# Two-layer transformer step: gated pooling, sliding-window attention, memory attention, convolutional FFN

A Trainium2 kernel in Tile, and a series of changes to it. Each change is traced through the code, then its result is given.

The 1088 token columns (1024 prompt, 64 sample) are held feature-major in three chunks of 384, 384 and 320, each as a high part `xh` and a low part `xl`. Weights pass through the three `stage` slots, are split the same way into the five `wtile` slots, and `mm3` adds three products per block in PSUM. Attention, gating and the feed-forward part run as static loops in which transposes and products of one token tile or hidden block are interleaved with projections of the next. The vector and scalar engines read PSUM out, and the GpSimd engine takes SBUF-only elementwise work. The framework derives the semaphores from tracked reads and writes, and a pool slot changes hands only when every access to its former tile is done.

## The inputs

The reference program's inputs, by name, type and shape:

~~~text
x_prompt: float32 [1, 1024, 1024]
x_sample: float32 [8, 8, 1024]
cache_pool: float32 [1, 8, 15, 512]
cache_swa_k: float32 [1, 8, 128, 4, 64]
cache_swa_v: float32 [1, 8, 128, 4, 64]
cache_mem_k: float32 [2, 8, 256, 4, 128]
cache_mem_v: float32 [2, 8, 256, 4, 128]
cache_ffn_conv: float32 [2, 8, 2, 2816]
mem_prompt: float32 [1, 256, 1024]
ln_mix: float32 [2, 1024]
ln_mem: float32 [2, 1024]
ln_memkv: float32 [2, 1024]
ln_ffn: float32 [2, 1024]
ab_w_in: float32 [1, 1024, 1536]
ab_v_gain: float32 [1, 512]
ab_w_s: float32 [1, 4, 128, 128]
ab_b_s: float32 [1, 4, 128]
ab_pool_w: float32 [1, 4, 128, 128]
ab_pool_scale: float32 [1, 512]
ab_w_out: float32 [1, 1024, 1024]
c_w_qkv: float32 [1, 1024, 1536]
c_q_gain: float32 [1, 64]
c_k_gain: float32 [1, 64]
c_sinks: float32 [1, 16]
c_w_o: float32 [1, 1024, 1024]
m_w_q: float32 [2, 1024, 512]
m_w_kv: float32 [2, 1024, 1024]
m_q_gain: float32 [2, 128]
m_k_gain: float32 [2, 128]
m_w_o: float32 [2, 512, 1024]
f_w_up: float32 [2, 1024, 5632]
f_conv_w: float32 [2, 3, 2816]
f_conv_b: float32 [2, 2816]
f_w_down: float32 [2, 2816, 1024]
~~~

## The kernel

This version passes the check below. Parts that the changes do not touch are left out, as marked.

~~~python
from contextlib import ExitStack
import numpy as np
import concourse.bass as bass
import concourse.tile as tile
from concourse import mybir
from concourse._compat import with_exitstack
F32 = mybir.dt.float32
F32R = mybir.dt.float32r
AF = mybir.ActivationFunctionType
ALU = mybir.AluOpType
AX = mybir.AxisListType
PSUM = bass.MemoryType.PSUM
EPS = 1e-6
D = 1024
KB = 8
DFF = 2816
HB = 22
CHS = [(0, 384), (384, 384), (768, 320)]
NT = 9
NEG = -1.0e30
C_BAND = 0
C_SMASK = 256
C_HMASK = 392
C_CNT = 396
C_SB = 460
C_TRIL = 460
C_COS = 588
C_SIN = 732
C_SEL = 876
C_SM = 1004
C_ID = 1006
C_END = 1134
# ... lines 33 to 67 left out
):
    nc = tc.nc
    V, S, P, T = nc.vector, nc.scalar, nc.gpsimd, nc.tensor
    mm = T.matmul
    def pool(name, bufs=1, **kw):
        return tc.tile_pool(name=name, bufs=bufs, reuse_waits="tile", **kw)
# ... lines 74 to 80 left out
    def f(ap):
        return ap.bitcast(F32)
    def psA():
        return pa.tile([128, 512], F32, tag="a", name="psa")
    def psB():
        return pb.tile([128, 512], F32, tag="b", name="psb")
    def stage():
        return wp.tile([128, 1024], F32, tag="st", name="st", bufs=3)
    def wtile():
        return wp.tile([128, 2, 1024], F32R, tag="w", name="w", bufs=5)
    def tmp():
        return tp.tile([128, 384], F32, tag="t", name="t", bufs=5)
    def small(tag="s", w=8, bufs=12):
        return sm.tile([128, w], F32, tag=tag, name=tag, bufs=bufs)
    cst = cp.tile([128, C_SB], F32, name="cst")
    idt = cp.tile([128, 128], F32, name="idt")
    nc.sync.dma_start(out=idt, in_=consts[:, C_ID:C_ID + 128])
    epst = cp.tile([128, 1], F32, name="epst")
    V.memset(epst, EPS)
    warm = cp.tile([128, 1], F32, name="warm")
    S.activation(warm, epst, AF.Copy)
    ones = cp.tile([128, 128], F32, name="ones")
    V.memset(ones, 1.0)
    mhalf = cp.tile([128, 8], F32, name="mhalf")
    V.memset(mhalf, -0.5)
    def tr(out, in_, rows=128):
        T.transpose(out, in_, idt[:rows, :rows])
    xh = [xp.tile([128, KB, n], F32R, name=f"xh{c}") for c, (_, n) in enumerate(CHS)]
    xl = [xp.tile([128, KB, n], F32R, name=f"xl{c}") for c, (_, n) in enumerate(CHS)]
    gmt = cp.tile([128, 16], F32, name="gmt")
    vec = cp.tile([128, 234], F32, name="vec")
    snk = cp.tile([128, 16], F32, name="snk")
    nsnk = cp.tile([128, 16], F32, name="nsnk")
    snks = cp.tile([128, 2], F32, name="snks")
    nsnks = cp.tile([128, 2], F32, name="nsnks")
# ... lines 116 to 123 left out
    def load_mix_gain():
        st = stage()
        nc.scalar.dma_start(out=st[0:16, 0:128], in_=ln_mix.rearrange("l (k p) -> (l k) p", p=128))
        ps = psB()
        tr(ps[:, 0:16], st[0:16, 0:128], 16)
        V.tensor_copy(gmt, ps[:, 0:16])
    def load_vectors():
# ... lines 131 to 161 left out
        for two in range(2):
            V.memset(gcol[64 * two:64 * two + 16, :], 1.0)
    def split_w(st, shape, gain, eng=None):
        if gain is not None:
            v = st.rearrange("p (k m) -> p k m", k=shape[0])
            P.tensor_tensor(out=v, in0=v, in1=gain.unsqueeze(2).to_broadcast([128, shape[0], shape[1]]), op=ALU.mult)
        w = wtile()
        S.activation(w[:, 0, :], st, AF.Copy)
        (eng or P).tensor_tensor(out=w[:, 1, :], in0=st, in1=f(w[:, 0, :]), op=ALU.subtract)
        return w
    def load_cols(src, c0, gain=None, k=KB, eng=None):
        st = stage()
        m = 1024 // k
        nc.sync.dma_start(out=st.rearrange("p (k m) -> p k m", k=k),
                          in_=src[:, c0:c0 + m].rearrange("(k p) m -> p k m", p=128))
        w = split_w(st, (k, m), gain, eng)
        return w.rearrange("p s (k m) -> p s k m", k=k)
    def load_rows(src, r, c0, gain=None):
        st = stage()
        nc.sync.dma_start(out=st.rearrange("p (k m) -> p k m", k=2),
                          in_=src[r * 256:r * 256 + 256, c0:c0 + 512].rearrange("(k p) m -> p k m", p=128))
        w = split_w(st, (2, 512), gain, V if r % 2 else P)
        return w.rearrange("p s (k m) -> p s k m", k=2)
    def mm3(out, ah, al, bh, bl, first, last):
        mm(out, lhsT=ah, rhs=bh, start=first, stop=False)
        mm(out, lhsT=ah, rhs=bl, start=False, stop=False)
        mm(out, lhsT=al, rhs=bh, start=False, stop=last)
    def proj_fm(w, c):
        n = CHS[c][1]
        ps = psA()
        for k in range(KB):
            mm3(ps[:, :n], w[:, 0, k, :], w[:, 1, k, :], xh[c][:, k, :], xl[c][:, k, :], k == 0, k == KB - 1)
        return ps
    def tile_of(t):
        return t // 3, (t % 3) * 128, (128 if t < 8 else 64)
    def proj_tm(ws, t, mid=None):
        c, o, w = tile_of(t)
        ps = psA()
        for k in range(KB):
            wt = ws[k // 2]
            mm3(ps[:w, :], xh[c][:, k, o:o + w], xl[c][:, k, o:o + w], wt[:, 0, k % 2, :], wt[:, 1, k % 2, :],
                k == 0, k == KB - 1)
            if k == 3 and mid:
                mid()
        return ps
    acc = [None] * 3
    def new_acc(c):
        acc[c] = tp.tile([128, CHS[c][1]], F32, tag=f"acc{c}", name=f"acc{c}")
    def split_x(c, m, src, alt=False):
        n = CHS[c][1]
        S.activation(xh[c][:, m, :], src, AF.Copy)
        (P if alt and m % 2 == 0 else V).tensor_tensor(out=xl[c][:, m, :], in0=src, in1=f(xh[c][:, m, :]), op=ALU.subtract)
        if m == 0:
            new_acc(c)
            S.activation(acc[c], src, AF.Square)
        else:
            sq = tmp()
            S.activation(sq[:, :n], src, AF.Square)
            E = P if m % 2 else V
            E.tensor_tensor(out=acc[c], in0=acc[c], in1=sq[:, :n], op=ALU.add)
    def x_update(c, m, ps):
        n = CHS[c][1]
        t1 = tmp()[:, :n]
        V.tensor_tensor(out=t1, in0=ps[:, :n], in1=f(xh[c][:, m, :]), op=ALU.add)
        P.tensor_tensor(out=t1, in0=t1, in1=f(xl[c][:, m, :]), op=ALU.add)
        split_x(c, m, t1)
    def rsq(out, in_, scale):
        w = in_.shape[-1]
        ms = small()
        V.tensor_scalar(ms[:in_.shape[0], :w], in_, scale, EPS, op0=ALU.mult, op1=ALU.add)
        P.tensor_tensor(out=out, in0=ms[:in_.shape[0], :w], in1=mhalf[:in_.shape[0], :w], op=ALU.pow)
    def norm_fm(c, pl):
        n = CHS[c][1]
        ps = psB()
        mm(ps[:, :n], lhsT=ones, rhs=acc[c], start=True, stop=True)
        sd = tmp()[:, :n]
        S.activation(sd, ps[:, :n], AF.Sqrt, bias=epst, scale=1.0 / D)
        rv = pl.tile([128, n], F32, tag=f"rv{c}", name=f"rv{c}")
        V.reciprocal(rv, sd)
        return rv
    def norm_tm(t, tag="r"):
        c, o, w = tile_of(t)
        ps = psB()
        mm(ps[:w, 0:2], lhsT=acc[c][:, o:o + w], rhs=ones[:, 0:2], start=True, stop=True)
        r = small(tag, 1, 3 if tag == "r" else 1)
        rsq(r[:w], ps[:w, 0:1], 1.0 / D)
        return r
    def split_act(pl, src_n, src, tag="s3"):
        t = pl.tile([128, 2, 384], F32R, tag=tag, name=tag)
        S.activation(t[:, 0, :src_n], src, AF.Copy)
        V.tensor_tensor(out=t[:, 1, :src_n], in0=src, in1=f(t[:, 0, :src_n]), op=ALU.subtract)
        return t
    def load_x(t, junk, ring):
        c, o, w = tile_of(t)
        st = ring[:, 1024 * (t % 4):1024 * (t % 4) + 1024]
        if t < 8:
            nc.sync.dma_start(out=st, in_=x_prompt[0, t * 128:t * 128 + 128, :])
        else:
            nc.sync.dma_start(out=st[:64, :], in_=x_sample.rearrange("n t d -> (n t) d"))
        for q in range(2):
            ps = psB().rearrange("p (k t) -> p k t", k=4)[:, :, :w]
            for k in range(4):
                tr(ps[:, k, :], st[:w, (4 * q + k) * 128:(4 * q + k + 1) * 128], w)
            hv = xh[c][:, 4 * q:4 * q + 4, o:o + w]
            S.activation(hv, ps, AF.Copy)
            V.tensor_tensor(out=xl[c][:, 4 * q:4 * q + 4, o:o + w], in0=ps, in1=f(hv), op=ALU.subtract)
        s2 = small()
        for q in range(2):
            j = junk()
            S.activation(j[:w], st[:w, 512 * q:512 * q + 512], AF.Square, accum_out=s2[:w, q:q + 1])
        ss = small(f"ss{t}", 1, 1)
        V.tensor_tensor(out=ss[:w], in0=s2[:w, 0:1], in1=s2[:w, 1:2], op=ALU.add)
        return ss
    def norm_start(c, sst, pl, junk):
# ... lines 276 to 284 left out
        rv = pl.tile([128, n], F32, tag=f"rv{c}", name=f"rv{c}")
# ... lines 286 to 288 left out
    def conv_ctx(l):
        cctx = cp.tile([128, HB, 16], F32, tag="cctx", name="cctx")
        src = cache_ffn_conv[l].rearrange("n r d -> (n r) d")
        ps = psB()
        for q in range(3):
            st = stage()
            nw = 1024 if q < 2 else 768
            nc.sync.dma_start(out=st[:16, :nw], in_=src[:, 1024 * q:1024 * q + nw])
            for k in range(nw // 128):
                hb = 8 * q + k
                tr(ps[:, 16 * hb:16 * hb + 16], st[:16, 128 * k:128 * k + 128], 16)
        V.tensor_copy(cctx.rearrange("p b r -> p (b r)"), ps[:, 0:352])
        cctxs[l] = cctx
    def mix0():
        w_in = ab_w_in[0]
        with ExitStack() as es:
            bp = es.enter_context(pool("m0"))
            u32 = bp.tile([128, 4, 1088], F32, name="u32")
            b32 = bp.tile([128, 4, 1088], F32, name="b32")
            wst = bp.tile([128, 4, 128], F32, name="wst")
            bd = bp.tile([64, 4, 64], F32, name="bd")
            bsb = bp.tile([128, 4, 128], F32, name="bsb")
            vgb = bp.tile([128, 512], F32, name="vgb")
            def vtile():
                return bp.tile([128, 512], F32, tag="vt", name="vt", bufs=3)
# ... lines 314 to 316 left out
            pwt = wk.tile([128, 2, 4, 128], F32R, name="pwt")
            cpt = wk.tile([128, 4, 128], F32, name="cpt")
            tails = wk.tile([128, 4, 136], F32, name="tails")
# ... lines 320 to 336 left out
            def prep_gate():
# ... lines 338 to 343 left out
                for g in range(4):
                    tr(ps[:, 128 * g:128 * g + 128], st[:, 128 * g:128 * g + 128])
                V.tensor_copy(wst.rearrange("p g i -> p (g i)"), ps)
                V.memset(bd, 0.0)
                for n in range(8):
                    nc.sync.dma_start(out=bd[8 * n:8 * n + 8, :, 8 * n:8 * n + 8], in_=wst[0:8, :, 0:8])
                nc.sync.dma_start(out=bsb, in_=ab_b_s[0].partition_broadcast(128))
                nc.sync.dma_start(out=vgb, in_=ab_v_gain[0].partition_broadcast(128))
            def windows(g):
                pp = pps[g]
                w = 2 << g
                cur = pp
                for i in range(g + 1):
                    k = 1 << i
                    lo = 2 * k - 1
                    nx = wk.tile([128, 1224], F32, tag="ws", name="ws", bufs=2)
                    E = V if i % 2 else P
                    E.tensor_tensor(out=nx[:, lo:1223], in0=cur[:, lo:1223], in1=cur[:, lo - k:1223 - k], op=ALU.add)
                    cur = nx
                V.tensor_tensor(out=cur[:, 15:31], in0=cur[:, 15:31], in1=cst[:, C_CNT + 16 * g:C_CNT + 16 * g + 16], op=ALU.mult)
                po = wk.tile([128, 1224], F32, tag="ws", name="ws", bufs=2)
                V.scalar_tensor_tensor(out=po[:, 0:1024], in0=cur[:, 15:1039], scalar=1.0 / w, in1=pp[:, 15:1039], op0=ALU.mult, op1=ALU.subtract)
                V.scalar_tensor_tensor(out=po[:, 1024:1088].rearrange("p (n t) -> p n t", t=8),
                                       in0=cur[:, 1039:1223].rearrange("p (n r) -> p n r", r=23)[:, :, 15:23], scalar=1.0 / w,
                                       in1=pp[:, 1039:1223].rearrange("p (n r) -> p n r", r=23)[:, :, 15:23], op0=ALU.mult, op1=ALU.subtract)
                V.tensor_copy(tails[:, g, 0:15], pp[:, 1024:1039])
# ... lines 370 to 372 left out
            def pool_mm(g, c):
                if g >= 0:
                    o, n = CHS[c]
                    s3 = split_act(s3p, n, pos[g][:, o:o + n])
                    ps = psB()
                    mm3(ps[:, :n], pwt[:, 0, g, :], pwt[:, 1, g, :], s3[:, 0, :n], s3[:, 1, :n], True, True)
                    S.activation(b32[:, g, o:o + n], ps[:, :n], AF.Copy, scale=p_scale[:, g:g + 1])
            def pu(g):
                if g == 0:
                    load_mix_gain()
                wpp = load_cols(w_in, 1024 + 128 * g, g_mix[0], eng=V if g == 0 else None)
                if g == 0:
                    for t in range(3):
                        sst[t] = load_x(t, vtile, ring)
                wu = load_cols(w_in, 128 * g, g_mix[0])
                pp = wk.tile([128, 1224], F32, tag="pp", name="pp", bufs=1)
                pps[g] = pp
                sv = pp[:, 1039:1223].rearrange("p (n r) -> p n r", r=23)
                for c, (o, n) in enumerate(CHS):
# ... lines 392 to 396 left out
                    else:
                        V.tensor_tensor(out=pp[:, 15 + o:1039], in0=ps[:, :256], in1=rv[c][:, :256], op=ALU.mult)
                        V.tensor_tensor(out=sv[:, :, 15:23], in0=ps[:, 256:320].rearrange("p (n t) -> p n t", t=8),
                                        in1=rv[c][:, 256:320].rearrange("p (n t) -> p n t", t=8), op=ALU.mult)
                    ps = proj_fm(wu, c)
                    if g == 0 and c < 2:
                        for t in range(3 * c + 3, 3 * c + 6):
                            sst[t] = load_x(t, vtile, ring)
                    pool_mm(g - 1, c)
                    t1 = tmp()[:, :n]
                    V.tensor_tensor(out=t1, in0=ps[:, :n], in1=rv[c], op=ALU.mult)
                    S.activation(u32[:, g, o:o + n], t1, AF.Gelu)
# ... lines 409 to 416 left out
            prep_gate()
            wv = [load_rows(w_in, r, 512, g_mix[0][:, 2 * r:2 * r + 2]) for r in range(4)]
            vts = {}
            def v_tile(t):
# ... lines 421 to 437 left out
            def gate(t):
# ... lines 439 to 445 left out
                sg = bp.tile([128, 4, 128], F32, tag="sg", name="sg", bufs=1)
# ... lines 447 to 480 left out
            for i, _ in enumerate(out_proj(src, lambda m: load_cols(ab_w_out[0], 128 * m), sp,
                                           [(g, c) for g in range(4) for c in range(3)])):
                if i == 11:
                    gate(7)
                    gate(8)
    def out_proj(src, loader, sp, order):
        ws = {}
        for g, c in order:
# ... lines 489 to 501 left out
    def head_norm(q, ps, nh, hd, r, view):
        w, n = ps.shape[0], nh * hd
        S.activation(q, ps, AF.Square, scale=r)
        ss = small()
        V.tensor_reduce(out=ss[:w, :nh], in_=q.rearrange("p (h d) -> p h d", h=nh), axis=AX.X, op=ALU.add)
        rs = small()
        rsq(rs[:w, :nh], ss[:w, :nh], 1.0 / hd)
        V.tensor_scalar(rs[:w, :nh], rs[:w, :nh], r, None, op0=ALU.mult)
        if len(view.shape) == 3:
            V.tensor_tensor(out=view, in0=ps.rearrange("p (h d) -> p h d", h=nh),
                            in1=rs[:w, :nh].unsqueeze(2).to_broadcast([w, nh, hd]), op=ALU.mult)
        else:
            a, b = view.shape[1:3]
            V.tensor_tensor(out=view, in0=ps.rearrange("p (a b d) -> p a b d", a=a, b=b),
                            in1=rs[:w, :nh].rearrange("p (a b) -> p a b", a=a).unsqueeze(3).to_broadcast([w, a, b, hd]), op=ALU.mult)
    def mem(l):
        sc = 128.0 ** -0.5
        with ExitStack() as es:
            bp = es.enter_context(pool(f"mem{l}"))
            t2 = es.enter_context(pool(f"mem{l}t2", 4))
            kt = bp.tile([128, 4, 256], F32, name="kt")
            vm = bp.tile([128, 2, 512], F32, name="vm")
            kgb = bp.tile([128, 128], F32, name="kgb")
            nc.sync.dma_start(out=kgb, in_=m_k_gain[l].partition_broadcast(128))
            with ExitStack() as e2:
                mp = e2.enter_context(pool(f"mem{l}kv"))
                mt = mp.tile([128, 2, KB, 256], F32R, name="mt")
                rm = []
                for i in range(2):
                    st = stage()
                    nc.sync.dma_start(out=st, in_=mem_prompt[0, 128 * i:128 * i + 128, :])
                    sqm = mp.tile([128, 1024], F32, tag="sqm", name="sqm")
# ... lines 534 to 538 left out
                    for q in range(2):
                        ps = psB().rearrange("p (k t) -> p k t", k=4)
                        for k in range(4):
                            tr(ps[:, k, :], st[:, (4 * q + k) * 128:(4 * q + k + 1) * 128])
                        for k in range(4):
                            gk = g_memkv[l][:, 4 * q + k:4 * q + k + 1]
                            hv = mt[:, 0, 4 * q + k, 128 * i:128 * i + 128]
                            S.activation(hv, ps[:, k, :], AF.Copy, scale=gk)
                            V.scalar_tensor_tensor(out=mt[:, 1, 4 * q + k, 128 * i:128 * i + 128], in0=ps[:, k, :], scalar=gk, in1=f(hv),
                                                   op0=ALU.mult, op1=ALU.subtract)
                kns = []
                for kv in range(2):
                    ws = [load_rows(m_w_kv[l], r, 512 * kv) for r in range(4)]
                    for i in range(2):
# ... lines 553 to 557 left out
                        if kv == 0:
                            kn = t2.tile([128, 512], F32, tag="t2", name="t2")
                            kv3 = kn.rearrange("p (h d) -> p h d", h=4)
                            head_norm(kn, ps, 4, 128, rm[i], kv3)
                            P.tensor_tensor(out=kv3, in0=kv3, in1=kgb.unsqueeze(1).to_broadcast([128, 4, 128]), op=ALU.mult)
                            nc.sync.dma_start(out=o_mem_k[l, 0, 128 * i:128 * i + 128].rearrange("m h d -> m (h d)"), in_=kn)
                            kns.append(kn)
# ... lines 565 to 567 left out
                for i, kn in enumerate(kns):
                    pt = psB().rearrange("p (h m) -> p h m", h=4)
                    for h in range(4):
                        tr(pt[:, h, :], kn[:, 128 * h:128 * h + 128])
                    S.activation(kt[:, :, 128 * i:128 * i + 128], pt, AF.Copy)
            s3p = es.enter_context(pool(f"mem{l}s3", 8))
            k4 = es.enter_context(pool(f"mem{l}k4", 4))
            qtp = es.enter_context(pool(f"mem{l}qt", 2))
            otf = bp.tile([128, 4, 1088], F32, name="otf")
            def k4t():
                return k4.tile([128, 1024], F32, tag="k4", name="k4")
            wq = [load_rows(m_w_q[l], r, 0, g_mem[l][:, 2 * r:2 * r + 2]) for r in range(4)]
            qn = {}
            qts = {}
            pts = {}
            p4s = {}
            def qproj(t):
                c, o, w = tile_of(t)
                def mid():
                    if t:
                        trq(t - 1)
                    if t in (6, 8):
                        pv((t - 6) // 2)
                ps = proj_tm(wq, t, mid)
                r = norm_tm(t)
                q = t2.tile([128, 512], F32, tag="t2", name="t2")
                head_norm(q[:w], ps[:w], 4, 128, r[:w], q[:w].rearrange("p (h d) -> p h d", h=4))
                qn[t] = q
            def trq(t):
                c, o, w = tile_of(t)
                q = qn.pop(t)
                pt = psB().rearrange("p (h m) -> p h m", h=4)
                for h in range(4):
                    tr(pt[:, h, :w], q[:w, 128 * h:128 * h + 128], w)
                qt = qtp.tile([128, 4, 128], F32, tag="qt", name="qt")
                S.activation(qt[:, :, :w], pt[:, :, :w], AF.Copy, scale=mqg[l])
                qts[t] = qt
# ... lines 605 to 621 left out
            def scores(t):
                qt = qts.pop(t)
                pss = []
                for hh in range(2):
                    ps = psB().rearrange("p (h m) -> p h m", h=2)
                    for j in range(2):
                        mm(ps[:, j, :], lhsT=qt[:, 2 * hh + j, :], rhs=kt[:, 2 * hh + j, :], start=True, stop=True)
                    pss.append(ps)
                p4 = k4t().rearrange("p (h m) -> p h m", h=4)
                softmax(pss, 4, p4)
                p4s[t] = p4
            def trp(t):
                c, o, w = tile_of(t)
                if o == 0:
                    pts[c] = [s3p.tile([128, 2, 384], F32, tag="s3", name="s3") for _ in range(4)]
                p4 = p4s.pop(t)
                for hh in range(2):
                    ps = psB().rearrange("p (h k m) -> p h k m", h=2, k=2)
                    for j in range(2):
                        for kb in range(2):
                            tr(ps[:, j, kb, :], p4[:, 2 * hh + j, 128 * kb:128 * kb + 128])
                    S.activation(pts[c][2 * hh][:, :, o:o + 128], ps[:, 0], AF.Copy)
                    V.tensor_copy(pts[c][2 * hh + 1][:, :, o:o + 128], ps[:, 1])
            def pv(c):
                o, n = CHS[c]
                n = min(n, 1024 - o)
                for h in range(4):
                    ps = psB()
                    for kb in range(2):
                        mm(ps[:, :n], lhsT=vm[:, kb, 128 * h:128 * h + 128], rhs=pts[c][h][:, kb, :n], start=(kb == 0), stop=(kb == 1))
                    S.activation(otf[:, h, o:o + n], ps[:, :n], AF.Copy)
            qm = bp.tile([128, 1024], F32, name="qm")
            P.memset(qm, 0.0)
            def expand_q():
                qt = qts.pop(8)
                diag = qm.rearrange("p (n z) -> p n z", n=8)
                for h in range(4):
                    V.tensor_copy(diag[:, :, 40 * h:40 * h + 8], qt[:, h, 0:64].rearrange("p (n t) -> p n t", t=8))
            def sample_parts(half):
# ... lines 661 to 677 left out
                def score(j):
                    for h in range(4):
                        mm(ps[32 * j:32 * j + 32, 0:256], lhsT=qmv[:, j, h, :], rhs=ktn[j][:, h, :], start=(h == 0), stop=(h == 3))
# ... lines 681 to 692 left out
                p1 = t2.tile([128, 512], F32, tag="t2", name="t2")[:, 0:256].unsqueeze(1)
# ... lines 694 to 700 left out
                pts_ = t2.tile([128, 512], F32, tag="t2", name="t2")
# ... lines 702 to 709 left out
                om = t2.tile([128, 512], F32, tag="t2", name="t2")
                V.tensor_tensor(out=om.rearrange("p (h d) -> p h d", h=4), in0=po.rearrange("p (h d) -> p h d", h=4),
                                in1=cst[:, C_HMASK:C_HMASK + 4].unsqueeze(2).to_broadcast([128, 4, 128]), op=ALU.mult)
                o1 = t2.tile([128, 512], F32, tag="t2", name="t2")
                V.tensor_reduce(out=o1[:, 0:128], in_=om.rearrange("p (h d) -> p d h", h=4), axis=AX.X, op=ALU.add)
                yield
                yield
                pt = psB()
                tr(pt[:, 0:128], o1[:, 0:128])
                o_ = 1024 + 32 * half
                V.tensor_copy(otf[:, :, o_:o_ + 32].rearrange("p h (n t) -> p h n t", t=8),
                              pt[:, 0:128].rearrange("p (n h t) -> p h n t", n=4, h=4))
                yield
            for i in range(NT):
                qproj(i)
                if i:
                    scores(i - 1)
                if i > 1:
                    trp(i - 2)
            def all_samples():
                for half in range(2):
                    yield from sample_parts(half)
            parts = all_samples()
            wo = [load_cols(m_w_o[l], 256 * i, k=4) for i in range(4)]
            trq(8)
            expand_q()
            for j, (hf, c) in enumerate([(0, 0), (1, 0), (0, 1), (1, 1), (0, 2), (1, 2)]):
                o, n = CHS[c]
                if j == 4:
                    for _ in parts:
                        pass
                if hf == 0:
                    sp = [split_act(s3p, n, otf[:, k, o:o + n]) for k in range(4)]
                for m in range(4 * hf, 4 * hf + 4):
# ... lines 744 to 748 left out
                    x_update(c, m, ps)
                    if c == 0 and m == 1:
                        trp(7)
                    elif c == 0 and m == 2:
                        pv(2)
                    else:
                        next(parts, None)
                        next(parts, None)
    def ffn(l, last):
        with ExitStack() as es:
            bp = es.enter_context(pool(f"f{l}"))
            hp = es.enter_context(pool(f"f{l}h", 9))
            gpp = es.enter_context(pool(f"f{l}g", 3))
            x32 = [bp.tile([128, KB, n], F32, name=f"x32_{c}") for c, (_, n) in enumerate(CHS)]
            gtail = bp.tile([128, HB, 18], F32, name="gtail")
            cctx = cctxs[l]
            rv = [None] * 3
            cv_w = conv_v[l]
            hs = {}
            def gu(hb):
                wg = load_cols(f_w_up[l], 128 * hb, g_ffn[l])
                wu = load_cols(f_w_up[l], DFF + 128 * hb, g_ffn[l])
                prev = None
                for c, (o, n) in enumerate(CHS):
                    pg = proj_fm(wg, c)
                    if hb == 0:
                        rv[c] = norm_fm(c, bp)
                    gp = gpp.tile([128, 386], F32, tag="gp", name="gp")
                    if c == 0:
                        V.memset(gp[:, 0:2], 0.0)
                    else:
                        V.tensor_copy(gp[:, 0:2], prev[:, 384:386])
                    prev = gp
                    L = n
                    if c < 2:
                        V.tensor_tensor(out=gp[:, 2:2 + n], in0=pg[:, :n], in1=rv[c], op=ALU.mult)
                    else:
                        L = 336
                        V.tensor_tensor(out=gp[:, 2:258], in0=pg[:, :256], in1=rv[c][:, :256], op=ALU.mult)
                        sv = gp[:, 258:338].rearrange("p (n r) -> p n r", r=10)
                        V.tensor_copy(sv[:, :, 0:2], cctx[:, hb, :].rearrange("p (n r) -> p n r", r=2))
                        V.tensor_tensor(out=sv[:, :, 2:10], in0=pg[:, 256:320].rearrange("p (n t) -> p n t", t=8),
                                        in1=rv[c][:, 256:320].rearrange("p (n t) -> p n t", t=8), op=ALU.mult)
                        V.tensor_copy(gtail[:, hb, 0:2], gp[:, 256:258])
                        V.tensor_copy(gtail[:, hb, 2:18].rearrange("p (n r) -> p n r", r=2), sv[:, :, 8:10])
                    cv = tmp()
                    S.activation(cv[:, :L], gp[:, 2:2 + L], AF.Identity, bias=cv_w[:, 66 + hb:67 + hb], scale=cv_w[:, 44 + hb:45 + hb])
                    V.scalar_tensor_tensor(out=cv[:, :L], in0=gp[:, 1:1 + L], scalar=cv_w[:, 22 + hb:23 + hb], in1=cv[:, :L], op0=ALU.mult, op1=ALU.add)
                    V.scalar_tensor_tensor(out=cv[:, :L], in0=gp[:, 0:L], scalar=cv_w[:, hb:hb + 1], in1=cv[:, :L], op0=ALU.mult, op1=ALU.add)
                    ge = tmp()
                    if c < 2:
                        S.activation(ge[:, :n], cv[:, :n], AF.Gelu)
                    else:
                        S.activation(ge[:, :256], cv[:, :256], AF.Gelu)
                        S.activation(ge[:, 256:320].rearrange("p (n t) -> p n t", t=8),
                                     cv[:, 258:338].rearrange("p (n r) -> p n r", r=10)[:, :, 0:8], AF.Gelu)
                    P.tensor_tensor(out=ge[:, :n], in0=ge[:, :n], in1=rv[c], op=ALU.mult)
                    pu = proj_fm(wu, c)
                    V.tensor_tensor(out=ge[:, :n], in0=ge[:, :n], in1=pu[:, :n], op=ALU.mult)
                    hs[hb, c] = split_act(hp, n, ge[:, :n], "h")
            def load_down(i):
                return [load_rows(f_w_down[l], i, 512 * hf) for hf in range(2)]
            def down(i, wd=None):
                hbs = (2 * i, 2 * i + 1)
                wd = wd or load_down(i)
                fin = i == HB // 2 - 1
                for hf in range(2):
                    for c, (o, n) in enumerate(CHS):
                        for m in range(4 * hf, 4 * hf + 4):
                            ps = psB()
                            mo = 128 * (m % 4)
                            for j, hb in enumerate(hbs):
                                h = hs[hb, c]
                                mm3(ps[:, :n], wd[hf][:, 0, j, mo:mo + 128], wd[hf][:, 1, j, mo:mo + 128],
                                    h[:, 0, :n], h[:, 1, :n], j == 0, j == 1)
                            xm = x32[c][:, m, :]
                            if i == 0:
                                V.tensor_tensor(out=xm, in0=ps[:, :n], in1=f(xh[c][:, m, :]), op=ALU.add)
                                P.tensor_tensor(out=xm, in0=xm, in1=f(xl[c][:, m, :]), op=ALU.add)
                            else:
                                V.tensor_tensor(out=xm, in0=ps[:, :n], in1=xm, op=ALU.add)
                            if fin and not last:
                                split_x(c, m, xm, True)
                        if fin and last and hf:
                            final(c)
            def final(c):
                for t in range(3 * c, 3 * c + 3):
                    _, o, w = tile_of(t)
                    yt = stage()
                    for q in range(2):
                        ps = psB()
                        for k in range(4):
                            tr(ps[:w, 128 * k:128 * k + 128], x32[c][:, 4 * q + k, o:o + w])
                        if q:
                            S.activation(yt[:w, 512:1024], ps[:w], AF.Copy)
                        else:
                            V.tensor_copy(yt[:w, 0:512], ps[:w])
                    if t < 8:
                        nc.sync.dma_start(out=y_prompt[0, 128 * t:128 * t + 128, :], in_=yt)
                    else:
                        nc.sync.dma_start(out=y_sample.rearrange("n t d -> (n t) d"), in_=yt[:64])
            for i in range(HB // 2):
                gu(2 * i)
                if i:
                    down(i - 1)
                gu(2 * i + 1)
            wd = load_down(HB // 2 - 1)
            if not last:
                down(HB // 2 - 1, wd)
            for q in range(3):
                ot = stage()
                nw = 1024 if q < 2 else 768
                for qq in range(0, nw, 512):
                    w_ = min(512, nw - qq)
                    ps = psB()
                    for k in range(w_ // 128):
                        tr(ps[:18, 128 * k:128 * k + 128], gtail[:, 8 * q + qq // 128 + k, :])
                    V.tensor_copy(ot[:18, qq:qq + w_], ps[:18, :w_])
                nc.sync.dma_start(out=o_conv_p[l, 0][:, 1024 * q:1024 * q + nw], in_=ot[0:2, :nw])
                nc.sync.dma_start(out=o_conv_s[l].rearrange("n r d -> (n r) d")[:, 1024 * q:1024 * q + nw], in_=ot[2:18, :nw])
            if last:
                down(HB // 2 - 1, wd)
    def swa():
        sc = 64.0 ** -0.5
        with ExitStack() as es:
            bp = es.enter_context(pool("swa"))
            qo = bp.tile([128, 8, 1088], F32, name="qo")
            if True:
# ... lines 877 to 880 left out
                def k4t():
                    return k4.tile([128, 1088], F32, tag="k4", name="k4")
                kt = kp.tile([128, 2, 1024], F32, name="kts")
                vv = kp.tile([128, 8, 256], F32, name="vv")
                ktn = bp.tile([128, 2, 64], F32, name="ktn")
                vs = bp.tile([64, 256], F32, name="vs")
                kgr = bp.tile([128, 64], F32, name="kgr")
                qgr = bp.tile([128, 16], F32, name="qgr")
                tabs = bp.tile([128, 2, 2, NT * 16], F32, name="tabs")
                nc.sync.dma_start(out=qgr, in_=c_q_gain[0, 0:16].partition_broadcast(128))
                nc.sync.dma_start(out=kgr, in_=c_k_gain[0].partition_broadcast(128))
                for i, gr in enumerate((qgr, kgr)):
                    nc.sync.dma_start(out=tabs[:, i].rearrange("p s d -> p (s d)"), in_=consts[:, C_COS:C_COS + 288])
                    tv = tabs[:, i].rearrange("p s (t d) -> p s t d", d=16)
                    for dst, gs in ((tv[:, 0], gr[:, 0:16]), (tv[:, 1, :, 0:8], gr[:, 8:16]), (tv[:, 1, :, 8:16], gr[:, 0:8])):
                        P.tensor_tensor(out=dst, in0=dst, in1=gs.unsqueeze(1).to_broadcast([128, NT, gs.shape[1]]), op=ALU.mult)
                P.memset(kgr[:, 0:16], 1.0)
                rt = {}
                def rope(gv, t, w, nh, qk):
                    co = tabs[:w, qk, 0, 16 * t:16 * t + 16]
                    si = tabs[:w, qk, 1, 16 * t:16 * t + 16]
                    ra = t2.tile([128, 128], F32, tag="ra", name="ra", bufs=1)
                    rb = t2.tile([128, 128], F32, tag="rb", name="rb", bufs=1)
                    rav = ra[:w, :nh * 16].rearrange("p (h d) -> p h d", h=nh)
                    rbv = rb[:w, :nh * 16].rearrange("p (h d) -> p h d", h=nh)
                    V.tensor_tensor(out=rav, in0=gv[:, :, 0:16], in1=co.unsqueeze(1).to_broadcast([w, nh, 16]), op=ALU.mult)
                    V.tensor_tensor(out=rbv[:, :, 0:8], in0=gv[:, :, 8:16], in1=si[:, 0:8].unsqueeze(1).to_broadcast([w, nh, 8]), op=ALU.mult)
                    V.tensor_tensor(out=rbv[:, :, 8:16], in0=gv[:, :, 0:8], in1=si[:, 8:16].unsqueeze(1).to_broadcast([w, nh, 8]), op=ALU.mult)
                    V.tensor_tensor(out=gv[:, :, 0:16], in0=rav, in1=rbv, op=ALU.add)
                wkv = [load_rows(c_w_qkv[0], r, 1024, g_mix[1][:, 2 * r:2 * r + 2]) for r in range(4)]
                kns = {}
                def kv_tile(t):
# ... lines 913 to 923 left out
                    q = t2.tile([128, 512], F32, tag="pT", name="pT", bufs=4)
# ... lines 925 to 927 left out
                    if t >= 7:
                        qg = t2.tile([128, 512], F32, tag="gq", name="gq", bufs=2)
# ... lines 930 to 937 left out
                def trk(t):
                    c, o, w = tile_of(t)
                    q = kns.pop(t)
                    pt = psB().rearrange("p (g m) -> p g m", g=4)
                    for g in range(2):
                        tr(pt[:, g, :w], q[:w, 128 * g:128 * g + 128], w)
                    dst = kt[:, :, 128 * t:128 * t + 128] if t < 8 else ktn
                    S.activation(dst, pt[:, 0:2, :w], AF.Copy, scale=gcol[:, 1:2])
                def q_tile(wq, t, g, mid):
                    c, o, w = tile_of(t)
                    ps = proj_tm(wq, t, mid)
                    gq = t2.tile([128, 512], F32, tag="gq", name="gq", bufs=2)
                    head_norm(gq[:w], ps[:w], 8, 64, rt[t][:w], gq[:w].rearrange("p (j two d) -> p two j d", two=2, d=64))
                    rope(gq[:w].rearrange("p (h d) -> p h d", d=64), t, w, 8, 0)
                    kns[t] = gq
                def trq(t, g):
                    c, o, w = tile_of(t)
                    gq = kns.pop(t)
                    pt = psB().rearrange("p (j m) -> p j m", j=4)
                    for j in range(4):
                        tr(pt[:, j, :w], gq[:w, 128 * j:128 * j + 128], w)
                    S.activation(qo[:, 4 * g:4 * g + 4, 128 * t:128 * t + w], pt[:, :, :w], AF.Copy, scale=gcol[:, 0:1])
                p4q = {}
                def scores(t, g):
# ... lines 962 to 975 left out
                    for two in range(2):
# ... lines 977 to 989 left out
                        E = P if two else V
# ... lines 991 to 993 left out
                def trp(t, g):
                    p4s = p4q.pop(t)
                    nb = min(t, 1) + 1
                    for two in range(2):
                        for kb in range(nb):
                            pt = psA()
                            for j in range(4):
                                tr(pt[:, 128 * j:128 * j + 128], p4s[two][:, j, 128 * kb:128 * kb + 128])
                            pT = t2.tile([128, 512], F32, tag="pT", name="pT", bufs=4)
                            if kb:
                                S.activation(pT, pt, AF.Copy)
                            else:
                                V.tensor_copy(pT, pt)
                            pTs[two, kb] = pT
                def pv(t, g):
                    nb = min(t, 1) + 1
                    po = psA()
                    for kb in range(nb):
                        for two in range(2):
                            mm(po[64 * two:64 * two + 64, :], lhsT=vv[:, t + 1 - nb + kb, 64 * (2 * g + two):64 * (2 * g + two) + 64],
                               rhs=pTs[two, kb], start=(kb == 0), stop=(kb == nb - 1))
                    S.activation(qo[:, 4 * g:4 * g + 4, 128 * t:128 * t + 128], po.rearrange("p (j m) -> p j m", j=4), AF.Copy)
                def samples():
# ... lines 1017 to 1038 left out
                    qs = t2.tile([128, 512], F32, tag="gq", name="gq", bufs=2).rearrange("p (n h t) -> p n h t", n=8, h=8)
# ... lines 1040 to 1105 left out
                    ob = t2.tile([128, 512], F32, tag="pT", name="pT", bufs=4)
# ... lines 1107 to 1126 left out
                nc.sync.dma_start(out=o_swa_ks[0, :, 0:120], in_=cache_swa_k[0, :, 8:128])
                nc.sync.dma_start(out=o_swa_vs[0, :, 0:120], in_=cache_swa_v[0, :, 8:128])
                seq = [(t, g) for g in range(2) for t in range(NT)]
                wq = None
                for i, (t, g) in enumerate(seq):
                    if t == 0:
                        wq = [load_rows(c_w_qkv[0], r, 512 * g, g_mix[1][:, 2 * r:2 * r + 2]) for r in range(4)]
                    def mid():
                        if i == 0:
                            trk(7)
                        else:
                            trq(*seq[i - 1])
                        if i > 2 and seq[i - 3][0] < 8:
                            pv(*seq[i - 3])
                    q_tile(wq, t, g, mid)
                    if i == 0:
                        trk(8)
                    if i > 1 and seq[i - 2][0] < 8:
                        trp(*seq[i - 2])
                    if i and seq[i - 1][0] < 8:
                        scores(*seq[i - 1])
                trq(8, 1)
                pv(6, 1)
                smp = samples()
                for _ in range(2):
                    next(smp)
                trp(7, 1)
                next(smp)
                pv(7, 1)
                e2.close()
                sp = es.enter_context(pool("swao", 5))
# ... lines 1158 to 1172 left out
_INS = ['x_prompt', 'x_sample', 'cache_pool', 'cache_swa_k', 'cache_swa_v', 'cache_mem_k', 'cache_mem_v',
# ... lines 1174 to 1177 left out
_OUTS = [(1, 1024, 1024), (8, 8, 1024), (1, 1, 15, 512), (1, 8, 15, 512), (1, 8, 8, 512),
         (1, 1, 128, 4, 64), (1, 1, 128, 4, 64), (1, 8, 128, 4, 64), (1, 8, 128, 4, 64),
         (2, 1, 256, 4, 128), (2, 1, 256, 4, 128), (2, 1, 2, 2816), (2, 8, 2, 2816)]
def kernel(**inputs):
# ... lines 1182 to 1185 left out
    for name in _INS + ["consts"]:
        a = np.ascontiguousarray(inputs[name]) if name != "consts" else _shape_consts()
        arrays[f"in_{name}_dram"] = a
        args.append(nc.dram_tensor(f"in_{name}_dram", a.shape, mybir.dt.from_np(a.dtype), kind="ExternalInput").ap())
    for i, shape in enumerate(_OUTS):
        args.append(nc.dram_tensor(f"out_{i}_dram", shape, F32, kind="ExternalOutput").ap())
# ... lines 1192 to 1196 left out
~~~

## The check

Each version is built for the chip and then run in the instruction-level simulator with its race detector on. The run must end, and the outputs must be finite and agree with the reference within bounds. A version can fail by a data race (a PSUM bank conflict among them), a semaphore race, a deadlock, NaN or inf, wrong values, a read of memory that it has not written, or a refusal by the build. The simulator fills memory that was never written with NaN and refuses most reads of bytes that still belong to an earlier tile. Tile gives a tile its slot at its first write; tiles of one tag take their slots in the order in which the code first writes them, while other ready work may be reordered; a deadlock over slots is found when the kernel is built.

## Change 1, to the kernel above

~~~diff
--- before.py
+++ after.py
@@ -251,13 +251,15 @@
         S.activation(t[:, 0, :src_n], src, AF.Copy)
         V.tensor_tensor(out=t[:, 1, :src_n], in0=src, in1=f(t[:, 0, :src_n]), op=ALU.subtract)
         return t
-    def load_x(t, junk, ring):
-        c, o, w = tile_of(t)
+    def fetch_x(t, ring):
         st = ring[:, 1024 * (t % 4):1024 * (t % 4) + 1024]
         if t < 8:
             nc.sync.dma_start(out=st, in_=x_prompt[0, t * 128:t * 128 + 128, :])
         else:
             nc.sync.dma_start(out=st[:64, :], in_=x_sample.rearrange("n t d -> (n t) d"))
+    def load_x(t, junk, ring):
+        c, o, w = tile_of(t)
+        st = ring[:, 1024 * (t % 4):1024 * (t % 4) + 1024]
         for q in range(2):
             ps = psB().rearrange("p (k t) -> p k t", k=4)[:, :, :w]
             for k in range(4):
@@ -357,8 +359,7 @@
                     k = 1 << i
                     lo = 2 * k - 1
                     nx = wk.tile([128, 1224], F32, tag="ws", name="ws", bufs=2)
-                    E = V if i % 2 else P
-                    E.tensor_tensor(out=nx[:, lo:1223], in0=cur[:, lo:1223], in1=cur[:, lo - k:1223 - k], op=ALU.add)
+                    V.tensor_tensor(out=nx[:, lo:1223], in0=cur[:, lo:1223], in1=cur[:, lo - k:1223 - k], op=ALU.add)
                     cur = nx
                 V.tensor_tensor(out=cur[:, 15:31], in0=cur[:, 15:31], in1=cst[:, C_CNT + 16 * g:C_CNT + 16 * g + 16], op=ALU.mult)
                 po = wk.tile([128, 1224], F32, tag="ws", name="ws", bufs=2)
@@ -383,8 +384,13 @@
                 wpp = load_cols(w_in, 1024 + 128 * g, g_mix[0], eng=V if g == 0 else None)
                 if g == 0:
                     for t in range(3):
+                        fetch_x(t, ring)
+                wu = load_cols(w_in, 128 * g, g_mix[0])
+                if g == 0:
+                    fetch_x(3, ring)
+                    for t in range(3):
                         sst[t] = load_x(t, vtile, ring)
-                wu = load_cols(w_in, 128 * g, g_mix[0])
+                        fetch_x(t + 4, ring)
                 pp = wk.tile([128, 1224], F32, tag="pp", name="pp", bufs=1)
                 pps[g] = pp
                 sv = pp[:, 1039:1223].rearrange("p (n r) -> p n r", r=23)
@@ -402,6 +408,8 @@
                     if g == 0 and c < 2:
                         for t in range(3 * c + 3, 3 * c + 6):
                             sst[t] = load_x(t, vtile, ring)
+                            if t in (3, 4):
+                                fetch_x(t + 4, ring)
                     pool_mm(g - 1, c)
                     t1 = tmp()[:, :n]
                     V.tensor_tensor(out=t1, in0=ps[:, :n], in1=rv[c], op=ALU.mult)
@@ -731,8 +739,6 @@
                     yield from sample_parts(half)
             parts = all_samples()
             wo = [load_cols(m_w_o[l], 256 * i, k=4) for i in range(4)]
-            trq(8)
-            expand_q()
             for j, (hf, c) in enumerate([(0, 0), (1, 0), (0, 1), (1, 1), (0, 2), (1, 2)]):
                 o, n = CHS[c]
                 if j == 4:
@@ -750,8 +756,10 @@
                     if c == 0 and m == 1:
                         trp(7)
                     elif c == 0 and m == 2:
+                        trq(8)
+                        expand_q()
                         pv(2)
-                    else:
+                    elif c > 0 or m > 2:
                         next(parts, None)
                         next(parts, None)
     def ffn(l, last):
@@ -766,8 +774,9 @@
             cv_w = conv_v[l]
             hs = {}
             def gu(hb):
-                wg = load_cols(f_w_up[l], 128 * hb, g_ffn[l])
-                wu = load_cols(f_w_up[l], DFF + 128 * hb, g_ffn[l])
+                eng = V if hb == 0 else None
+                wg = load_cols(f_w_up[l], 128 * hb, g_ffn[l], eng=eng)
+                wu = load_cols(f_w_up[l], DFF + 128 * hb, g_ffn[l], eng=eng)
                 prev = None
                 for c, (o, n) in enumerate(CHS):
                     pg = proj_fm(wg, c)
@@ -808,7 +817,7 @@
                     hs[hb, c] = split_act(hp, n, ge[:, :n], "h")
             def load_down(i):
                 return [load_rows(f_w_down[l], i, 512 * hf) for hf in range(2)]
-            def down(i, wd=None):
+            def down(i, wd=None, hook=None):
                 hbs = (2 * i, 2 * i + 1)
                 wd = wd or load_down(i)
                 fin = i == HB // 2 - 1
@@ -829,6 +838,8 @@
                                 V.tensor_tensor(out=xm, in0=ps[:, :n], in1=xm, op=ALU.add)
                             if fin and not last:
                                 split_x(c, m, xm, True)
+                        if hook and (hf, c) == (0, 0):
+                            hook()
                         if fin and last and hf:
                             final(c)
             def final(c):
~~~

The change splits `fetch_x` from `load_x`, puts the `windows` additions and first `gu` weight splits on the vector engine, delays `trq(8)` and `expand_q`, and adds an uncalled `hook` to `down`. Two things are to be checked: whether each `ring` quarter holds tile `t` from its fetch until `load_x(t)` has read it, and whether `qm` is filled before `parts` first reads it.

`st` is quarter `t % 4` of `ring`. Tiles 0 to 3 are fetched first. Then come `load_x(0)`, fetch 4, `load_x(1)`, fetch 5, `load_x(2)`, fetch 6. Chunk 0 runs `load_x(3)`, fetch 7, `load_x(4)`, fetch 8, `load_x(5)`, and chunk 1 loads 6, 7 and 8. Each tile is fetched once before its `load_x`. Each refill stands after the eight transposes and two `AF.Square` reads of the tile four earlier, so the tracked write-after-read edge holds the DMA back. Tile 8 fills 64 rows, and `st[:w]` reads 64.

`P.memset(qm, 0.0)` and `expand_q` write `qm`. Calling `all_samples()` runs none of the generator's body. With `c == 0`, `m` 0 takes no branch, `m` 1 runs `trp(7)`, `m` 2 runs `trq(8)`, `expand_q()` and `pv(2)`, and the first `next(parts, None)` is at `m` 3. `qn[8]` keeps one of four `t2` slots until `trq(8)`, before `sample_parts` asks for any. The loop at `j == 4` drains `parts` before chunk 2 of `otf` is split.

Verdict: it passes the check.

Result: the version passed the check.

## Change 2, to the kernel above

~~~diff
--- before.py
+++ after.py
@@ -258,6 +258,9 @@
             nc.sync.dma_start(out=st, in_=x_prompt[0, t * 128:t * 128 + 128, :])
         else:
             nc.sync.dma_start(out=st[:64, :], in_=x_sample.rearrange("n t d -> (n t) d"))
+    def load_x(t, junk, ring):
+        c, o, w = tile_of(t)
+        st = ring[:, 1024 * (t % 4):1024 * (t % 4) + 1024]
         for q in range(2):
             ps = psB().rearrange("p (k t) -> p k t", k=4)[:, :, :w]
             for k in range(4):
~~~

The change inserts a second `def load_x` header, with its `tile_of` and `st` lines, between the DMA branch and the transposes of the existing `load_x`. Two things are to be checked: whether every part of `ring` that the transposes and the `AF.Square` activations read has been written by an input DMA, and whether the `load_x` that `pu` calls returns the `ss` tile stored in `sst[t]`.

Both `def load_x(t, junk, ring):` headers stand at the same indentation in the enclosing function, so the name is bound twice and the second body is kept. The first body now ends after its `if t < 8:` statement with its `else`. That statement holds the two `nc.sync.dma_start` lines that bring `x_prompt` and `x_sample` into `ring`, and no call reaches it. `pu(0)` calls `load_x(t, vtile, ring)` with the second binding. For `t` 0 that body sets `st` to columns 0 to 1023 of `ring` and goes straight to `tr(ps[:, k, :], st[:w, (4 * q + k) * 128:(4 * q + k + 1) * 128], w)`. The eight transposes and the two `AF.Square` activations read 128 rows of that quarter, which no input DMA has filled. The version reads memory it has not written, and those bytes would go into `xh[0]` and `xl[0]`.

The second body still ends in `return ss`, so `sst[t]` receives a tile and the binding holds. The value in it comes from the same unfilled quarter, so the kept return changes nothing.

Verdict: it reads memory that it has not written, or goes out of bounds.

Result: the version read memory that it had not written, or went out of bounds.

~~~text
RuntimeError: Attempt to read data for sbuf tensor b32_105 (id: 25) accessed memory that's uninitialized
~~~

## Change 3, on top of change 1

~~~diff
--- before.py
+++ after.py
@@ -863,22 +863,20 @@
                 if i:
                     down(i - 1)
                 gu(2 * i + 1)
+            def conv_out():
+                for q in range(3):
+                    ot = stage()
+                    nw = 1024 if q < 2 else 768
+                    for qq in range(0, nw, 512):
+                        w_ = min(512, nw - qq)
+                        ps = psB()
+                        for k in range(w_ // 128):
+                            tr(ps[:18, 128 * k:128 * k + 128], gtail[:, 8 * q + qq // 128 + k, :])
+                        V.tensor_copy(ot[:18, qq:qq + w_], ps[:18, :w_])
+                    nc.sync.dma_start(out=o_conv_p[l, 0][:, 1024 * q:1024 * q + nw], in_=ot[0:2, :nw])
+                    nc.sync.dma_start(out=o_conv_s[l].rearrange("n r d -> (n r) d")[:, 1024 * q:1024 * q + nw], in_=ot[2:18, :nw])
             wd = load_down(HB // 2 - 1)
-            if not last:
-                down(HB // 2 - 1, wd)
-            for q in range(3):
-                ot = stage()
-                nw = 1024 if q < 2 else 768
-                for qq in range(0, nw, 512):
-                    w_ = min(512, nw - qq)
-                    ps = psB()
-                    for k in range(w_ // 128):
-                        tr(ps[:18, 128 * k:128 * k + 128], gtail[:, 8 * q + qq // 128 + k, :])
-                    V.tensor_copy(ot[:18, qq:qq + w_], ps[:18, :w_])
-                nc.sync.dma_start(out=o_conv_p[l, 0][:, 1024 * q:1024 * q + nw], in_=ot[0:2, :nw])
-                nc.sync.dma_start(out=o_conv_s[l].rearrange("n r d -> (n r) d")[:, 1024 * q:1024 * q + nw], in_=ot[2:18, :nw])
-            if last:
-                down(HB // 2 - 1, wd)
+            down(HB // 2 - 1, wd, conv_out)
     def swa():
         sc = 64.0 ** -0.5
         with ExitStack() as es:
@@ -1150,7 +1148,7 @@
                         if i > 2 and seq[i - 3][0] < 8:
                             pv(*seq[i - 3])
                     q_tile(wq, t, g, mid)
-                    if i == 0:
+                    if i == 1:
                         trk(8)
                     if i > 1 and seq[i - 2][0] < 8:
                         trp(*seq[i - 2])
~~~

The change wraps the convolution-tail output in `conv_out`, run as a hook inside the last `down` of both layers, and moves `trk(8)` from iteration 0 to iteration 1 in `swa`. Two things are to be checked: whether `gtail` is complete and `stage()` slots can be obtained when `conv_out` runs, and whether the tile in `kns[8]` can stay live until `trk(8)` without blocking a tile written earlier.

Each `gu(hb)` writes columns 0 to 1 and 2 to 17 of `gtail[:, hb, :]` at `c` 2. `gu(2 * i)` and `gu(2 * i + 1)` for `i` 0 to 10 write all 22 blocks before `down(HB // 2 - 1, wd, conv_out)` in code. `hook()` runs there once, at `(hf, c) == (0, 0)`, and transposes 8 + 8 + 6 = 22 blocks. Of the three `st` slots, those of `load_down` are released once `split_w` has read them, and each `ot` after its two output DMAs. `final` takes its first `yt` later, at `hf` 1, so no stage tile waits on later code.

`kv_tile` writes tiles of tags "pT", four slots, and "gq", two. `trp` writes its first "pT" tile at `i` 2, after `trk(8)`. If tile 8 keeps a "gq" slot, iteration 1 still gets the other, because `mid()` runs `trq(*seq[0])` before `head_norm` writes `gq`. Key 8 of `kns` is not reassigned before `i` 8. `ktn` is written before the first `scores` call, later in iteration 1.

Verdict: it passes the check.

Result: the version passed the check.
